# A change to a kernel

A Trainium2 kernel in Tile. Each change is traced through the code before it is run; then its result is given, and at the end why.

## The inputs

From the reference program:

~~~python
D_MODEL = 1024
BATCH = 1
SEQ = 1024
DEPTH = 1
CTX_LEN = 256
GRID_W = 64
D_RNN = 1024
N_LRU_BLOCKS = 16
LRU_BLOCK = D_RNN // N_LRU_BLOCKS
CONV_W = 4
LRU_C = 8.0
N_HEADS = 16
HEAD_DIM = 64
D_NA = N_HEADS * HEAD_DIM
WIN_R = 8
WIN_C = 16
QBLK_C = 16
KBLK_C = 32
ROPE_BASE = 10000.0
N_EXPERTS = 16
D_EXPERT = 2048
EC_CAPACITY = 2
IN_SIZES = (D_RNN, D_RNN, D_NA, D_NA, D_NA, D_MODEL, D_MODEL)
N_IN = sum(IN_SIZES)
EPS = 1e-6
NEG_INF = -1e30
kernel_name = 'hybrid_rglru_natten_ecmoe_dit_layer'
_drawn_inputs = setup_inputs
def setup_inputs(seed: int = 0) -> dict:
    key = jax.random.key(seed)
    ks = jax.random.split(key, 24)
    f32 = jnp.float32
    def nrm(k, shape, fan_in):
        return jax.random.normal(k, shape, f32) * (fan_in ** -0.5)
    def small(k, shape):
        return 0.02 * jax.random.normal(k, shape, f32)
    u = jax.random.uniform(ks[14], (DEPTH, 2, D_RNN), f32, minval=0.9, maxval=0.999)
    p = u ** (1.0 / LRU_C)
    lam = jnp.log(p) - jnp.log1p(-p)
    return {
        'x': jax.random.normal(ks[0], (BATCH, SEQ, D_MODEL), f32),
        'c': jax.random.normal(ks[1], (BATCH, D_MODEL), f32),
        'ctx': jax.random.normal(ks[2], (BATCH, CTX_LEN, D_MODEL), f32),
        'c_ctx': jax.random.normal(ks[3], (D_MODEL,), f32),
        'w_mod': nrm(ks[4], (DEPTH, D_MODEL, 6 * D_MODEL), D_MODEL),
        'b_mod': small(ks[5], (DEPTH, 6 * D_MODEL)),
        'w_in': nrm(ks[6], (DEPTH, D_MODEL, N_IN), D_MODEL),
        'b_in': small(ks[7], (DEPTH, N_IN)),
        'conv_w': nrm(ks[8], (DEPTH, CONV_W, D_RNN), CONV_W),
        'conv_b': small(ks[9], (DEPTH, D_RNN)),
        'lru_wa': nrm(ks[10], (DEPTH, 2, N_LRU_BLOCKS, LRU_BLOCK, LRU_BLOCK), LRU_BLOCK),
        'lru_ba': small(ks[11], (DEPTH, 2, D_RNN)),
        'lru_wi': nrm(ks[12], (DEPTH, 2, N_LRU_BLOCKS, LRU_BLOCK, LRU_BLOCK), LRU_BLOCK),
        'lru_bi': small(ks[13], (DEPTH, 2, D_RNN)),
        'lru_lambda': lam,
        'na_rpb': 0.1 * jax.random.normal(ks[15], (DEPTH, N_HEADS, 2 * WIN_R - 1, 2 * WIN_C - 1), f32),
        'w_proj_rnn': nrm(ks[16], (DEPTH, D_RNN, D_MODEL), D_RNN),
        'w_proj_na': nrm(ks[17], (DEPTH, D_NA, D_MODEL), D_NA),
        'w_out': nrm(ks[18], (DEPTH, D_MODEL, D_MODEL), D_MODEL),
        'w_router': nrm(ks[19], (DEPTH, D_MODEL, N_EXPERTS), D_MODEL),
        'w_exp_gate': nrm(ks[20], (DEPTH, N_EXPERTS, D_MODEL, D_EXPERT), D_MODEL),
        'w_exp_up': nrm(ks[21], (DEPTH, N_EXPERTS, D_MODEL, D_EXPERT), D_MODEL),
        'w_exp_down': nrm(ks[22], (DEPTH, N_EXPERTS, D_EXPERT, D_MODEL), D_EXPERT),
        'final_norm': 1.0 + small(ks[23], (D_MODEL,)),
    }
def setup_inputs(seed=0):
    import zlib
    import numpy as np
    out = dict(_drawn_inputs(seed))
    spreads = {}
    factors = {'lru_ba': 22.211, 'lru_bi': 8.0, 'na_rpb': 23.407, 'final_norm': 8.725}
    for name, (base, spread) in spreads.items():
        noise = np.random.default_rng([zlib.crc32(name.encode()), seed]).standard_normal(out[name].shape)
        drawn = base * np.exp(spread * noise) if base else spread * noise
        out[name] = __import__('jax').numpy.asarray(drawn.astype(out[name].dtype))
    for name, factor in factors.items():
        out[name] = (out[name] * factor).astype(out[name].dtype)
    return out
~~~

## The kernel

This version passes the check below. Parts that the changes do not touch are left out, as marked.

~~~python
from collections import deque
from itertools import chain, repeat
import numpy as np
import concourse.bacc as bacc
import concourse.bass as bass
import concourse.tile as tile
from concourse import mybir
from concourse.bass_utils import run_bass_kernel_spmd
from concourse.masks import make_identity
F32 = mybir.dt.float32
F32R = mybir.dt.float32r
I32 = mybir.dt.int32
# ... lines 13 to 18 left out
D = 1024
SEQ = 1024
CTX = 256
NT = SEQ + CTX
# ... lines 23 to 28 left out
BCOLS = 1408
# ... lines 30 to 48 left out
def raw(t, off, dims):
    return bass.AP(tensor=t.tensor, offset=t.offset + off, ap=dims)
class Stream:
# ... lines 52 to 61 left out
    def load(self, engine=None):
        while self.nload < len(self.chunks) and self.free:
# ... lines 64 to 67 left out
            dst = t if shape is None else t.rearrange("p (a b) -> p a b", a=shape[0])
            (engine or self.k.nc.sync).dma_start(dst, src)
            self.raws[i] = (t, slot)
            self.nload += 1
    def finish(self, engine=None):
        if self.pending:
            lo, x, hi, rslot = self.pending.popleft()
            (engine or self.lo_engine).tensor_sub(lo, x, hi)
            self.free.append(rslot)
    def split(self, most=9, defer=False, pieces=1):
        k = self.k
        most += self.nsplit
        while self.nsplit < min(self.nload, most) and self.chunks[self.nsplit][2] and self.pfree:
# ... lines 81 to 84 left out
            x, rslot = self.raws.pop(i)
            if pieces > 1:
# ... lines 87 to 90 left out
                self.free.append(rslot)
# ... lines 92 to 95 left out
            self.pending.append((lo, x, hi, rslot))
# ... lines 97 to 100 left out
    def release(self):
        for i in self.held:
            if i in self.raws:
                self.free.append(self.raws.pop(i)[1])
            if i in self.parts:
                self.pfree.append(self.parts.pop(i)[2])
# ... lines 107 to 111 left out
    def take(self, hold=False, most=9):
# ... lines 113 to 116 left out
        self.held.append(i)
# ... lines 118 to 124 left out
        hi, lo = self.take(hold, most)
        return hi.rearrange("p (k n) -> p k n", k=8), lo.rearrange("p (k n) -> p k n", k=8)
def weave(*gens):
    live = [[0.0, n, g] for n, g in enumerate(gens)]
# ... lines 129 to 135 left out
class Kernel:
    def __init__(self, tc, I, out, dbg=None):
        self.tc, self.nc, self.I, self.out, self.dbg = tc, tc.nc, I, out, dbg or {}
        self.hi_engine = "act"
    def hi_copy(self, hi, x):
        if self.hi_engine == "act":
            self.nc.scalar.copy(hi, x)
        else:
            self.nc.vector.tensor_copy(hi, x)
    def mm3(self, out, wh, wl, xh, xl, first, last):
        mm = self.nc.tensor.matmul
        mm(out, wh, xh, start=first, stop=False)
        mm(out, wh, xl, start=False, stop=False)
        mm(out, wl, xh, start=False, stop=last)
    def halves(self, part):
        return [self.hip2.tile([128, 2048], F32R, name=f"x{i}{part}").rearrange("p (k n) -> p k n", k=4)
                for i in range(2)]
    def pk(self, name, j=None, n=1):
# ... lines 154 to 157 left out
    def run(self):
        tc, nc = self.tc, self.nc
        P = self.pools = {}
        left = []
        def open_(name, side="left", **kw):
            cm = tc.tile_pool(name=name, side=side, **kw)
            pool = cm.__enter__()
            return pool, cm
        self.open_ = open_
        self.const, c0 = open_("const", bufs=1)
        self.dram, c1 = open_("dram", bufs=1, space=DRAM)
        self.hip, c2 = open_("hip", bufs=1)
        self.ringp, c3 = open_("ringp", bufs=1)
        dr = lambda name, shape: self.dram.tile(shape, F32, name=name)
        self.d_q = self.dram.tile([16, 128, SEQ], F32R, name="d_q")
        self.d_k = self.dram.tile([16, 128, NT], F32R, name="d_k")
# ... lines 174 to 180 stand in the diff
        self.d_xn2 = dr("d_xn2", [SEQ, D + 16])
        self.d_acc = dr("d_acc", [SEQ, D])
        self.stages()
        for c in (c3, c2, c1, c0):
            c.__exit__(None, None, None)
    def stages(self):
        self.setup()
        self.stage_qkv()
        self.stage_lru()
# ... lines 190 to 192 left out
    def setup(self):
        nc, c = self.nc, self.const
        I = self.I
        self.par = c.tile([128, NPK], F32, name="par")
        nc.scalar.dma_start(self.par, I["pk"])
# ... lines 198 to 202 left out
        def tiled(name, n, split):
            for i in range(n):
                W.append((I[name][i], None, split))
        for i in range(12):
            W.append((I["wqkv"][i], None, True))
        for i in range(16):
            W.append((I["wrnn"][i], None, True))
        for i in range(8):
            W.append((I["wpr"][i % 4], None, True))
        for h in range(2):
            for i in range(4):
                W.append((I["wpn"][i], None, True))
            for i in range(4):
                W.append((I["wout"][i], None, True))
        self.first_expert = len(W)
        wg, wu, wd = I["w_exp_gate"], I["w_exp_up"], I["w_exp_down"]
        for e in range(NEXP):
            for f in range(4):
                for w in (wg, wu):
                    for kh in range(2):
                        W.append((raw(w, e * D * DEXP + kh * 4 * 128 * DEXP + f * 512,
                                      [[DEXP, 128], [128 * DEXP, 4], [1, 512]]), (4,), True))
            for f2 in range(8):
                W.append((raw(wd, e * DEXP * D + f2 * 256 * D, [[D, 128], [128 * D, 2], [1, D]]), (2,), True))
# ... lines 227 to 229 left out
    def rstd(self, pool, ss, n):
        nc = self.nc
        v = pool.tile([128, n], F32, name="rs_v", tag="rs_v")
        nc.vector.tensor_scalar(v, ss, 1.0 / D, EPS, op0=ALU.mult, op1=ALU.add)
# ... lines 234 to 240 left out
        nc.vector.tensor_scalar(t, t, -0.5, 1.5, op0=ALU.mult, op1=ALU.add)
# ... lines 242 to 246 left out
    def strip(self, t, s, w=D):
        return raw(t, 8 * s * w, [[64 * w, 16], [w, 8], [1, w]])
    def unit(self, out, hi, lo, c0, tok, n, step=None):
        for k in range(8):
            self.mm3(out, hi[:, k, c0:c0 + 128], lo[:, k, c0:c0 + 128],
                     self.xh[:, k, tok:tok + n], self.xl[:, k, tok:tok + n], k == 0, k == 7)
            if step is not None:
                step()
    def stage_qkv(self):
        nc, I, S = self.nc, self.I, self.S
        ps, cps = self.open_("psq", bufs=1, space=PSUM)
        st, cst = self.open_("st0", bufs=1)
        wp, cwp = self.open_("wmp", side="right", bufs=1)
        x_t, wm = {}, []
        def load_x(t, eng):
            x_t[t] = st.tile([128, D], F32, name="xin", tag="xin", bufs=8)
            src = self.strip(I["x"], t) if t < 8 else I["ctx"][(t - 8) * 128:(t - 7) * 128, :]
            eng.dma_start(x_t[t], src)
        def load_wm(i):
            t = wp.tile([128, 2048], F32, name="wm", tag="wm", bufs=4)
            nc.sync.dma_start(t, I["wm"][i])
            wm.append(t)
# ... lines 269 to 274 left out
        cc = self.pk("c", 0, 16)
        sil = st.tile([128, 16], F32, name="sil")
        nc.scalar.activation(sil, cc, AF.Tanh, scale=0.5)
        nc.vector.scalar_tensor_tensor(sil, sil, 1.0, cc, op0=ALU.add, op1=ALU.mult)
# ... lines 279 to 304 left out
        def shifted(g, k):
# ... lines 306 to 308 left out
            nc.scalar.activation(r[:, :n * 128], pts.pop((g, k))[:, :n * 128], AF.Identity,
                                 scale=modc[:, k, 1, m:m + 1], bias=modc[:, k, 0, m:m + 1])
            filled[g, k] = r
        def fill(g, k):
# ... lines 313 to 316 left out
            r = filled.pop((g, k))
            nc.gpsimd.tensor_scalar(self.xh[:, k, cols], r[:, :n * 128], 1.0, 0.0, op0=ALU.mult, op1=ALU.add)
# ... lines 319 to 328 left out
        def split_wm(i):
            wh = wp.tile([128, 2048], F32R, name="wmh", tag="wmh", bufs=2)
            wl = wp.tile([128, 2048], F32R, name="wml", tag="wml", bufs=2)
            nc.scalar.copy(wh, wm[i])
# ... lines 333 to 336 left out
        def columns(h):
# ... lines 338 to 345 left out
            nc.vector.tensor_scalar(m[:, :, 1], m[:, :, 1], 1.0, None, op0=ALU.add)
        hat(0, wp.tile([128, 2, 512], F32, name="junk"))
        for i in range(8):
# ... lines 349 to 352 left out
            for k in range(8):
                ks = slice(k * 256, (k + 1) * 256)
                if i in parts:
                    for n, part in enumerate(parts[i]):
# ... lines 357 to 381 left out
        p, cp = self.open_("qkv", side="right", bufs=1)
        cos = p.tile([128, SEQ], F32, name="cos")
        sin = p.tile([128, SEQ], F32, name="sin")
# ... lines 385 to 390 left out
        nc.sync.dma_start(cos, I["cos"])
        nc.sync.dma_start(sin, I["sin"])
        bq8 = p.tile([128, 8], F32, name="bq8")
        nc.vector.tensor_scalar(bq8, self.pk("bq"), 0.125, None, op0=ALU.mult)
        def out_parts(dst, g, part, r, tok, n):
            hi = p.tile([128, 512], F32R, name="ohi", tag="ohi", bufs=3)
            nc.scalar.copy(hi[:, :n], r[:, :n])
            lo = p.tile([128, 512], F32R, name="olo", tag="olo", bufs=3)
            nc.vector.tensor_sub(lo[:, :n], r[:, :n], hi[:, :n])
            width = dst.shape[2]
            for h, o in ((hi, 0), (lo, 64)):
                nc.sync.dma_start(raw(dst.bitcast(F32), (g * 512 + o + part * 32) * width + tok,
                                      [[128 * width, 4], [width, 32], [1, n]]), h[:, :n].bitcast(F32))
        def mod_rows():
            ws = deque()
            def load(i):
                if i < 16:
                    ws.append(pl.tile([128, 2048], F32, name="wmr", tag="wmr", bufs=2))
                    nc.gpsimd.dma_start(ws[-1], I["wm"][8 + i])
# ... lines 410 to 413 left out
            for g in range(4):
                acc = pl.tile([128, D], F32, name="macc", tag="macc", bufs=2)
                rows = []
                for n in range(2):
                    rows.append(pl.tile([1, 512], F32, name="mrow", tag="mrow", bufs=2))
                    nc.sync.dma_start(rows[n], I["bmod"][g:g + 1, n * 512:(n + 1) * 512])
                for i in range(4):
# ... lines 421 to 423 left out
                    for k in range(1, 8):
                        nc.vector.scalar_tensor_tensor(a, w[:, k * 256:(k + 1) * 256], sil_c[:, k:k + 1], a,
                                                       op0=ALU.mult, op1=ALU.add)
# ... lines 427 to 430 left out
                for n in range(2):
# ... lines 432 to 438 left out
                    elif g == 2:
                        nc.vector.tensor_scalar(r, r, 1.0, None, op0=ALU.add)
                    nc.sync.dma_start(self.d_mod[g:g + 1, ns], r)
                    yield
        side = []
        def beside():
            for s in side:
                next(s, None)
        def rotary(which, g, hi, lo, tok, n, steps=(None, None), tags=("pq", "pq")):
            ab = []
            for x in range(2):
                pm = ps.tile([128, 512], F32, name=tags[x], tag=tags[x], bufs=4 if tags[x] == "pq" else 2)
                self.unit(pm[:, :n], hi, lo, x * 128, tok, n, steps[x])
                r = p.tile([128, 512], F32, name="qr", tag=f"qr{x}", bufs=2)
                if which == "q":
                    nc.scalar.activation(r[:, :n], pm[:, :n], AF.Identity, scale=0.125,
                                         bias=bq8[:, 2 * g + x:2 * g + x + 1])
                else:
                    nc.scalar.activation(r[:, :n], pm[:, :n], AF.Identity, bias=self.pk("bk", 2 * g + x))
                ab.append(r)
                beside()
            a, b = ab
            if tok < SEQ:
                cs, sn = cos[:, tok:tok + n], sin[:, tok:tok + n]
                t1 = p.tile([128, 512], F32, name="t1", tag="t1", bufs=2)
                t2 = p.tile([128, 512], F32, name="t2", tag="t2", bufs=2)
                nc.vector.tensor_mul(t1, a, cs)
                nc.gpsimd.tensor_mul(t2, b, sn)
                nc.vector.tensor_mul(a, a, sn)
                nc.gpsimd.tensor_mul(b, b, cs)
# ... lines 469 to 471 left out
            dst = self.d_q if which == "q" else self.d_k
            out_parts(dst, g, 0, a, tok, n)
            out_parts(dst, g, 1, b, tok, n)
# ... lines 475 to 477 left out
        for g in range(4):
            hi, lo = S.take8(most=0 if g == 0 else 9)
            if g == 0:
# ... lines 481 to 500 left out
                cst.__exit__(None, None, None)
                pl, cpl = self.open_("qkvl", bufs=1)
                bv = pl.tile([128, D], F32, name="bv")
                nc.gpsimd.dma_start(bv, raw(I["bv"], 0, [[0, 128], [1, D]]))
                side = [mod_rows()]
                rotary("k", 0, hi, lo, 1024, 256)
            else:
                for tok in (0, 512):
                    rotary("q", g, hi, lo, tok, 512)
                hi, lo = S.take8()
                for tok, n in ((0, 512), (512, 512), (1024, 256)):
                    rotary("k", g, hi, lo, tok, n)
            hi, lo = S.take8()
            for t2 in range(5):
# ... lines 515 to 521 left out
                o = pl.tile([128, 2, 256], F32, name="vo", tag="vo", bufs=4)
                nc.vector.tensor_add(o, pm, bv[:, None, g * 256:(g + 1) * 256].to_broadcast([128, 2, 256]))
                nc.sync.dma_start(raw(self.d_v, 2 * t2 * 128 * D + g * 256, [[D, 128], [128 * D, 2], [1, 256]]), o)
                beside()
        for s in side:
            for _ in s:
                pass
        cps.__exit__(None, None, None)
        cpl.__exit__(None, None, None)
        cp.__exit__(None, None, None)
    def softplus_neg(self, pool):
        nc = self.nc
        lam = self.pk("lam")
        n = 16
        t = pool.tile([128, NT], F32, name="xc", tag="xc", bufs=1)
# ... lines 537 to 540 left out
        nc.vector.tensor_scalar(z, e, 2.0, None, op0=ALU.add)
# ... lines 542 to 545 left out
        for m in (15, 13, 11, 9, 7, 5, 3, 1):
            nc.vector.tensor_mul(acc, acc, z2)
            nc.vector.tensor_scalar(acc, acc, 1.0 / m, None, op0=ALU.add)
        nc.vector.tensor_mul(acc, acc, z)
        nc.vector.tensor_scalar(a, lam, -1.0, 0.0, op0=ALU.mult, op1=ALU.max)
        nc.vector.scalar_tensor_tensor(acc, acc, 2.0, a, op0=ALU.mult, op1=ALU.add)
        cneg = self.const.tile([128, n], F32, name="cneg")
        cpos = self.const.tile([128, n], F32, name="cpos")
        nc.vector.tensor_scalar(cneg, acc, -4.0, None, op0=ALU.mult)
        nc.vector.tensor_scalar(cpos, acc, 4.0, None, op0=ALU.mult)
        return cneg, cpos
# ... lines 557 to 565 stand in the diff
            v = self.par[:, _cols[a][0]:_cols[b][1]]
            nc.vector.tensor_scalar(v, v, 0.5, None, op0=ALU.mult)
        lwr = [(last, first)[i].tile([128, 4, 128], F32, name=f"lwr{i}") for i in range(2)]
        for t in lwr:
            nc.gpsimd.memset(t, 0.0)
        lat, ctx = slice(CTX, NT), slice(0, CTX)
        T = {}
        def proj():
            done, ntg = 0.0, 0
# ... lines 575 to 577 left out
            def inputs(j):
# ... lines 579 to 581 left out
                for b in range(2):
                    nc.scalar.dma_start(lw[b * 64:(b + 1) * 64, :, b * 64:(b + 1) * 64], I["lw"][j, b * 64:(b + 1) * 64])
                hi, lo = both()
                xr = first.tile([128, 1286], F32, name="xr", tag="xr", bufs=1)
# ... lines 586 to 588 left out
                for tok, n in ((1024, 256), (0, 512), (512, 512)):
                    pm = ps.tile([128, 512], F32, name="pp", tag="pp", bufs=8)
                    self.unit(pm[:, :n], hi, lo, 0, tok, n)
                    done += 2.6 * n / 256
                    yield done
                    if tok == SEQ:
                        o, i_ = xr[:, 2:258], pm[:, :n]
                    else:
                        s0 = tok // 128
                        o = xr[:, 261:1285].rearrange("p (r s c) -> p s r c", r=16, s=8)[:, s0:s0 + 4]
                        i_ = pm.rearrange("p (s r c) -> p s r c", s=4, r=16)
                    nc.scalar.activation(o, i_, AF.Identity, bias=self.pk("bxr", j))
                T["xr", j] = xr
                assert j < 2 or ("tail", j - 2) in T
                g = last.tile([128, SEQ], F32, name="gel", tag="gel", bufs=2)
                for tok in (0, 512):
                    pm = ps.tile([128, 512], F32, name="pp", tag="pp", bufs=8)
                    self.unit(pm, hi, lo, 128, tok, 512)
                    done += 5.2
                    yield done
                    nc.vector.tensor_scalar(g[:, tok:tok + 512], pm, self.pk("byg", j), None, op0=ALU.add)
                nc.scalar.activation(g, g, AF.Gelu_apprx_tanh)
                T["gel", j] = g
            def gates(j):
                nonlocal done, ntg
                hi, lo = both()
                for c0, bias, dst in ((0, "bgr", self.d_tgr), (128, "bgn", self.d_tgn)):
                    for tok in (0, 512):
                        pm = ps.tile([128, 512], F32, name="pp", tag="pp", bufs=8)
                        self.unit(pm, hi, lo, c0, tok, 512)
                        done += 5.2
                        yield done
                        if j == 7 and ntg == 28:
                            o = lwr[0].rearrange("p a b -> p (a b)")
                        elif ntg % 3 == 2 and j < 7 or ntg == 29:
                            o = last.tile([128, 512], F32, name="tg", tag="tg", bufs=1)
                        else:
# ... lines 626 to 632 stand in the diff
            (nc.vector if j == 7 else nc.gpsimd).tensor_add(M[0][:, lat], M[0][:, lat], M[1][:, lat])
            while ("gel", j) not in T:
                done += 1
                yield done
            g = T.pop(("gel", j))
            T["tail", j] = True
# ... lines 639 to 645 stand in the diff
            done = 20.0
            yield done
            hsum = None
            for j in range(9):
                if j == 8:
                    yield from tail(7, hsum, done, step)
                    return
                step = STEPS if j < 7 else HURRY
                while ("xr", j) not in T:
                    done += 1
                    yield done
                xr = T.pop(("xr", j))
                lw = lwr[j % 2]
                lwh = first.tile([128, 4, 128], F32R, name="lwh", tag="lwh", bufs=1)
                lwl = first.tile([128, 4, 128], F32R, name="lwl", tag="lwl", bufs=1)
                nc.scalar.copy(lwh, lw)
                nc.vector.tensor_sub(lwl, lw, lwh)
                xc = first.tile([128, NT], F32, name="xc", tag="xc", bufs=1)
                w = [self.pk("convw", i * 8 + j) for i in range(4)]
                for o, x0, n in ((ctx, 0, CTX), (lat, 259, SEQ)):
                    nc.gpsimd.tensor_scalar(xc[:, o], xr[:, x0:x0 + n], w[0], self.pk("convb", j),
                                            op0=ALU.mult, op1=ALU.add)
                    for i in range(1, 4):
                        nc.vector.scalar_tensor_tensor(xc[:, o], xr[:, x0 + i:x0 + i + n], w[i], xc[:, o],
                                               op0=ALU.mult, op1=ALU.add)
                T["conv", j] = True
                xch = first.tile([128, NT], F32R, name="xch", tag="xch", bufs=1)
                nc.scalar.copy(xch, xc)
                xcl = first.tile([128, NT], F32R, name="xcl", tag="xcl", bufs=1)
# ... lines 675 to 680 left out
                A, TI, M = [], [], []
                for d in range(2):
                    col = d * 8 + j
                    cn, cpz = cneg[:, col:col + 1], cpos[:, col:col + 1]
                    tr = first.tile([128, NT], F32, name="tr", tag="tr", bufs=1)
                    ti = p.tile([128, NT], F32, name="ti", tag="ti", bufs=2)
                    for i, o in enumerate((tr, ti)):
                        for c0, n in ((0, 512), (512, 512), (1024, 256)):
# ... lines 689 to 691 left out
                            nc.scalar.activation(o[:, c0:c0 + n], pg[:, :n], AF.Tanh, scale=0.5,
                                                 bias=self.pk(("lba", "lbi")[i], col))
                        done += step[1]
                        yield done
                    a = p.tile([128, NT], F32, name="a", tag="a", bufs=2)
                    m = p.tile([128, NT], F32, name="m", tag="m", bufs=2)
                    nc.scalar.activation(a, tr, AF.Exp, scale=cn, bias=cn)
                    nc.scalar.activation(m, tr, AF.Tanh, scale=cpz, bias=cpz)
                    nc.vector.scalar_tensor_tensor(ti, ti, 1.0, xc, op0=ALU.add, op1=ALU.mult)
# ... lines 701 to 703 left out
                    nc.vector.scalar_tensor_tensor(m, tr, 1.0, m, op0=ALU.add, op1=ALU.mult)
                    yield done
                    A.append(a)
                    TI.append(ti)
                    M.append(m)
                for d in range(2):
                    nc.scalar.activation(M[d], M[d], AF.Sqrt, scale=0.25)
                yield done
                hs = []
                for d in range(2):
                    nc.vector.tensor_mul(TI[d], TI[d], M[d])
                    a, b, h = A[d], TI[d], M[d]
                    if d == 0:
                        nc.vector.tensor_tensor_scan(h, a, b, 0.0, op0=ALU.mult, op1=ALU.add)
                    else:
                        nc.vector.tensor_tensor_scan(h[:, ctx][:, ::-1], a[:, ctx][:, ::-1], b[:, ctx][:, ::-1], 0.0,
                                                     op0=ALU.mult, op1=ALU.add)
                        nc.vector.tensor_tensor_scan(h[:, lat][:, ::-1], a[:, lat][:, ::-1], b[:, lat][:, ::-1],
                                                     h[:, 0:1], op0=ALU.mult, op1=ALU.add)
                    done += step[3]
                    yield done
# ... lines 725 to 733 stand in the diff
        nc, I, S = self.nc, self.I, self.S
        self.hip2, self.c_hip2 = self.open_("hip2", side="right", bufs=1)
        p, cp = self.open_("attn", side="right", bufs=1)
        po, cpo = self.open_("attno", side="right", bufs=1)
        pk, cpk = self.open_("attnk", side="right", bufs=1)
        pb, cpb = self.open_("attnb", side="right", bufs=1)
        pl, cpl = self.open_("attnl", side="right", bufs=1)
        ps, cps = self.open_("psa", bufs=1, space=PSUM)
        L = {}
# ... lines 743 to 766 stand in the diff
                return 256, 0, 512, ((256, 0, 256), (512, SEQ, 256)), (0, 1, 8, 9)
            if s == 7:
                return 256, 896, 512, ((256, SEQ, 256), (512, 6 * 128, 256)), (8, 9, 6, 7)
            return 256, 256, 640, ((256, SEQ, 256), (512, (s - 1) * 128, 384)), (8, 9, s - 1, s, s + 1)
        units = [(pr, s, i) for pr in range(8) for s in range(8) for i in range(2)]
        state = {}
        def score(n):
            pr, s, i = units[n]
            h = 2 * pr + i
# ... lines 776 to 779 left out
            for a, k0, m in segs:
                for part in range(2):
                    nc.tensor.matmul(sp[:, a:a + m], q[:, s * 128:(s + 1) * 128], ks[part][:, k0:k0 + m],
                                     start=part == 0, stop=part == 1)
            e = p.tile([128, 640], F32, name="e", tag="e", bufs=5)
            mx = p.tile([128, 4], F32, name="mx", tag="mx", bufs=6)
            nc.vector.tensor_tensor_reduce(e[:, :w], sp[:, c0:c0 + w], b[:, b0:b0 + w], 1.0, -3.0e38,
                                           op0=ALU.add, op1=ALU.max, accum_out=mx[:, 0:1])
            nc.vector.tensor_scalar(mx[:, 1:2], mx[:, 0:1], -1.0, None, op0=ALU.mult)
            state[n] = [e, mx]
        def expo(n):
            w = keys(units[n][1])[2]
            e, mx = state[n]
            nc.scalar.activation(e[:, :w], e[:, :w], AF.Exp, bias=mx[:, 1:2], accum_out=mx[:, 2:3])
        def scale(n):
            pr, s, i = units[n]
# ... lines 796 to 799 left out
        def turn(n):
            pr, s, i = units[n]
# ... lines 802 to 807 left out
            nc.scalar.copy(et[:, :w], pt[:, :w])
            state[n] = et
        def values(n):
            first = n % 2 == 1
            if not first:
# ... lines 813 to 815 left out
            pr, s, i = units[n]
            if first and s % 4 == 0:
                L["pv"] = ps.tile([128, 512], F32, name="pv", tag="pv", bufs=1)
            pv = L["pv"]
            v = L["v", pr]
            tiles = keys(s)[4]
            for c, t in enumerate(tiles):
                if (c < 3) != first:
                    continue
                for j in range(2):
                    nc.tensor.matmul(pv[j * 64:(j + 1) * 64, (s % 4) * 128:(s % 4 + 1) * 128],
                                     v[:, t, j * 64:(j + 1) * 64], state[n - 1 + j][:, c * 128:(c + 1) * 128],
                                     start=c == 0, stop=c == len(tiles) - 1)
            if first:
                return
            del state[n - 1], state[n]
            if s % 4 == 3:
                hi = po.tile([128, 512], F32R, name="yoh", tag="yoh", bufs=1)
                nc.scalar.copy(hi, pv)
# ... lines 835 to 860 stand in the diff
                    values(n - 5)
                    done += 0.6
                if 0 <= n - 3 < N:
                    turn(n - 3)
                    done += 0.5
                if n < N:
                    expo(n)
                yield done
                if 0 <= n - 1 < N:
                    scale(n - 1)
        def project():
# ... lines 872 to 902 stand in the diff
                        j = 2 * i + x
                        xs = slice(x * 128, (x + 1) * 128)
                        tg = tgs.pop((hf, j))
                        fetch_gate(hf + (j + 1) // 8, (j + 1) % 8)
                        pm = ps.tile([128, 512], F32, name="pr", tag="pr", bufs=1)
                        for k in range(8):
                            self.mm3(pm, hi[:, k, xs], lo[:, k, xs], yh[k // 4][:, k % 4], yl[k // 4][:, k % 4],
                                     k == 0, k == 7)
                            if k % 2 == 1:
                                done += 0.8 * f
# ... lines 913 to 929 stand in the diff
        for i in range(2):
# ... lines 931 to 937 stand in the diff
        nc, I, S = self.nc, self.I, self.S
        self.sel, self.c_sel = self.open_("select", side="right", bufs=1)
        rt, self.c_route = self.open_("route", side="right", bufs=1)
        self.rt = rt
        p, cp = self.open_("merge", bufs=1)
        mix, c_mix = self.open_("mix", side="right", bufs=1)
        ps, cps = self.open_("psm", bufs=1, space=PSUM)
        wr = self.par[:, _cols["wr"][0]:_cols["wr"][1]].rearrange("p (k e) -> p k e", k=8)
        room = self.sel.tile([128, 2048], F32, name="sel")
# ... lines 947 to 951 left out
        self.An = p.tile([16, SEQ], F32, name="An")
# ... lines 953 to 959 left out
        nc.gpsimd.dma_start(wide[:, :256].rearrange("p (i n) -> p i n", i=2), I["tiles"])
# ... lines 961 to 963 left out
        nc.gpsimd.dma_start(mr, raw(self.d_mod, D, [[128, 16], [1, 128]]))
# ... lines 965 to 968 left out
        def router(step):
            pt = ps.tile([128, 16], F32, name="pa", tag="pa", bufs=1)
            if step == 0:
# ... lines 972 to 974 left out
                nc.vector.tensor_reduce(wsh, wr2.rearrange("p k e -> p e k"), axis=AX.X, op=ALU.add)
# ... lines 976 to 979 left out
        def load_x(s, eng):
            xts[s] = p.tile([128, D + 16], F32, name="xt", tag="xt", bufs=4)
            eng.dma_start(xts[s][:, :D], self.strip(I["x"], s))
        def load_row(i):
            name = ("g1", "sh2", "sc2")[i]
            rows[name] = p.tile([128, D], F32, name=f"row_{name}")
            nc.scalar.dma_start(rows[name], raw(self.d_mod, i * D, [[0, 128], [1, D]]))
        def add_up(s, i2, pm, eng):
# ... lines 988 to 990 left out
            given("dve", 0.7 + 0.7 * (eng is nc.vector))
            eng.tensor_add(xts[s][:, ns], xts[s][:, ns], r)
# ... lines 993 to 998 left out
        def roots(s, n):
            v, y, t = (p.tile([128, n], F32, name=f"rs{i}", tag=f"rs{i}_{n}", bufs=2) for i in range(3))
            nc.vector.scalar_tensor_tensor(v, ss[:, s:s + n, 0], EPS, ss[:, s:s + n, 1], op0=ALU.add, op1=ALU.add)
# ... lines 1002 to 1005 left out
        def roots_b(s):
            n, v, y, t = roots2.pop(s)
# ... lines 1008 to 1012 left out
            nc.vector.tensor_scalar(t, t, -0.5, 1.5, op0=ALU.mult, op1=ALU.add)
# ... lines 1014 to 1018 left out
        def turn_x(s, i2):
# ... lines 1020 to 1024 left out
            nc.scalar.copy(xT[s][:, 4 * i2:4 * i2 + 4], pt)
            given("pe", 0.45)
        pls = {}
        def logits(s, i2):
            if i2 == 0:
                pls[s] = ps.tile([128, 16], F32, name="pl", tag="pl", bufs=1)
# ... lines 1031 to 1033 left out
            if i2 == 1:
                nc.scalar.copy(aff[:, s], pls.pop(s))
        def softmax(s):
            a = aff[:, s]
            m = p.tile([128, 4], F32, name="sm", tag="sm", bufs=2)
            nc.vector.scalar_tensor_tensor(a, a, rstds[s], cst, op0=ALU.mult, op1=ALU.add)
            nc.vector.tensor_reduce(m[:, 0:1], a, axis=AX.X, op=ALU.max)
            nc.vector.tensor_scalar(m[:, 1:2], m[:, 0:1], -1.0, None, op0=ALU.mult)
            nc.scalar.activation(a, a, AF.Exp, bias=m[:, 1:2], accum_out=m[:, 2:3])
            sm[s] = m
        sm = {}
        def softmax_b(s):
            a, m = aff[:, s], sm.pop(s)
# ... lines 1047 to 1057 left out
        def store(s):
            nc.gpsimd.tensor_copy(xts[s][:, D:], aff[:, s])
            nc.gpsimd.dma_start(self.strip(self.d_xn2, s, D + 16), xts.pop(s))
        w = [some(128) for i in range(2)]
        pair, both = some(256), some(256)
        def turn_an(s):
            pt = ps.tile([16, 128], F32, name="pa", tag="pa", bufs=1)
            nc.tensor.transpose(pt, aff[:, s], self.ident)
            nc.scalar.copy(self.An.rearrange("e (r s c) -> e s r c", r=16, s=8)[:, s],
                           pt.rearrange("e (r c) -> e r c", r=16))
        halves, copies = {}, {}
# ... lines 1069 to 1071 left out
        def turn_b(s):
            pt = ps.tile([128, 128], F32, name="pa", tag="pa", bufs=1)
            nc.tensor.transpose(pt, copies.pop(s).rearrange("p a b -> p (a b)"), self.ident)
            halves[s] = rt.tile([128, 128], F32, name="half", tag="half")
            for h in (slice(0, 64), slice(64, 128)):
                nc.scalar.copy(halves[s][h, :64], pt[h, h])
# ... lines 1078 to 1085 left out
        def ordered(x, y, ds):
            for n, d in enumerate(ds):
# ... lines 1088 to 1105 left out
        def sorted_pair(s, out):
            half = halves.pop(s)
# ... lines 1108 to 1181 left out
        def fetch(n):
            if n < 16:
                hf, j = divmod(n, 8)
                for name, src in (("tgl", self.d_tgn), ("m1", self.d_m1)):
                    pre[n, name] = mix.tile([128, 512], F32, name=name, tag=name, bufs=2)
                    nc.sync.dma_start(pre[n, name], src[j, :, hf * 512:(hf + 1) * 512])
        def mixed(hf, n, hi, lo, x, mh, ml):
            yh, yl = self.yn[hf]
# ... lines 1190 to 1192 left out
            def part(pm, ks, x):
# ... lines 1194 to 1216 left out
        def product(pm, i, t, hi, lo, mh, ml, ks=range(8)):
# ... lines 1218 to 1223 left out
        for hf in range(2):
# ... lines 1225 to 1285 left out
        for t in range(4):
            s = 4 + t
            for i in range(4):
# ... lines 1289 to 1292 left out
                if t == i == 0:
                    first = [ps.tile([128, 512], F32, name="mm", tag="mm", bufs=4) for u in range(3)]
# ... lines 1295 to 1373 left out
    def stage_route(self, ps, a, A):
# ... lines 1375 to 1379 left out
        self.tok = rt.tile([128, 8, 2], BF16, name="tok")
# ... lines 1381 to 1413 left out
    def stage_experts(self):
        nc, I, S, rt = self.nc, self.I, self.S, self.rt
# ... lines 1416 to 1427 left out
        def expert_list(e):
# ... lines 1429 to 1431 left out
            pl = ps.tile([128, 2], F32, name="pt", tag="pt", bufs=2)
            for t in range(8):
                nc.tensor.matmul(pl, oh[:, t], self.tok[:, t], start=t == 0, stop=t == 7)
            part = p.tile([128, 1], F32, name="part", tag="part", bufs=1)
# ... lines 1436 to 1471 left out
        for e in range(NEXP):
            xh, xl, gate = X.pop(e)
            hh = p.tile([128, 16, 128], F32R, name="hh", tag="hh", bufs=1)
            hl = p.tile([128, 16, 128], F32R, name="hl", tag="hl", bufs=1)
# ... lines 1476 to 1509 left out
            po = ps.tile([128, D], F32, name="po", tag="po", bufs=1)
# ... lines 1511 to 1557 left out
    def stage_final(self, p, po, gate, g2):
# ... lines 1559 to 1588 left out
        ys = {}
# ... lines 1590 to 1611 left out
def body(tc, I, out, dbg=None):
# ... lines 1613 to 1638 left out
def _bias_rows(rpb):
# ... lines 1640 to 1642 left out
    for r in range(16):
        rs = min(max(r - 4, 0), 8)
        dr = slice(rs - r + 7, rs - r + 15)
# ... lines 1646 to 1656 left out
def prep(x, c, ctx, c_ctx, w_mod, b_mod, w_in, b_in, conv_w, conv_b, lru_wa, lru_ba, lru_wi, lru_bi, lru_lambda,
         na_rpb, w_proj_rnn, w_proj_na, w_out, w_router, w_exp_gate, w_exp_up, w_exp_down, final_norm):
    A = lambda t: np.asarray(t)
# ... lines 1660 to 1671 left out
    pk = {
# ... lines 1673 to 1703 left out
def kernel(**inputs):
    ins = prep(**inputs)
    nc = bacc.Bacc("TRN2", target_bir_lowering=False, num_devices=1)
    I = {n: nc.dram_tensor(n, a.shape, mybir.dt.from_np(a.dtype), kind="ExternalInput").ap() for n, a in ins.items()}
# ... lines 1708 to 1712 left out
~~~

## The check

Each version is built for the chip and then run in the instruction-level simulator with its race detector on. The run must end, and the outputs must be finite and agree with the reference within bounds. A version can fail by a data race, a semaphore race, a deadlock, NaN or inf, wrong values, a read of memory that it has not written, or a refusal by the build. The simulator fills memory that was never written with NaN and refuses most reads of bytes that still belong to an earlier tile. Tile gives a tile its slot at its first write; tiles of one tag take their slots in the order in which the code first writes them, while other ready work may be reordered; a deadlock over slots is found when the kernel is built. The race detector takes semaphore waits and drains, with what follows from them, as order. Queue order serves between TensorE's matmuls and transposes, except in the row-tile case below; on another engine it does not order a compute instruction's write after an earlier compute instruction's read, whatever the distance. It also counts as data races, when nothing orders them, two engines on one PSUM bank and 32-partition quadrant, reads included; two matmuls from different row tiles of one tiling mode into one bank and quadrant; and two Pool instructions in which different Q7 cores both read or both write the same 16 partitions, the cores being counted from each operand's start partition. A wait on an engine's compute instruction covers its earlier compute instructions. Most reads of SBUF or PSUM bytes last written under another tensor's name are refused, padding included.

## Change 1, to the kernel above

~~~diff
--- before.py
+++ after.py
@@ -174,7 +174,7 @@
         self.d_v = dr("d_v", [10, 128, D])
         self.d_tgr = dr("d_tgr", [8, 128, SEQ])
         self.d_tgn = dr("d_tgn", [8, 128, SEQ])
-        self.d_yr = dr("d_yr", [8, 128, SEQ])
+        self.d_yr = [self.dram.tile([8, 128, SEQ], F32R, name="d_yr" + part) for part in "hl"]
         self.d_yn = [self.dram.tile([8, 128, SEQ], F32R, name="d_yn" + part) for part in "hl"]
         self.d_m1 = dr("d_m1", [8, 128, SEQ])
         self.d_mod = dr("d_mod", [4, D])
@@ -557,9 +557,9 @@
     def stage_lru(self):
         nc, I, S = self.nc, self.I, self.S
         tgp, ctg = self.open_("tgp", side="right", bufs=1)
-        first, cfirst = self.open_("lru1", side="right", bufs=1)
         p, cp = self.open_("lru2", side="right", bufs=1)
         last, clast = self.open_("lru3", side="right", bufs=1)
+        first, cfirst = self.open_("lru1", side="right", bufs=1)
         ps, cps = self.open_("psl", bufs=1, space=PSUM)
         cneg, cpos = self.softplus_neg(first)
         for a, b in (("lba", "lbi"), ("bgr", "bgn")):
@@ -626,7 +626,7 @@
                             o = tgp.tile([128, 512], F32, name="tg", tag="tg", bufs=2)
                         ntg += 1
                         nc.scalar.activation(o, pm, AF.Tanh, scale=0.5, bias=self.pk(bias, j))
-                        nc.sync.dma_start(dst[j, :, tok:tok + 512], o)
+                        nc.gpsimd.dma_start(dst[j, :, tok:tok + 512], o)
             for kind, j in LRU_ORDER:
                 yield from (inputs(j) if kind == "in" else gates(j))
         def tail(j, M, done, step):
@@ -639,7 +639,12 @@
             gv = g.rearrange("p (s r c) -> p s r c", s=8, r=16)
             hv = M[0][:, lat].rearrange("p (r s c) -> p s r c", r=16, s=8)
             nc.vector.tensor_mul(gv, gv, hv)
-            (nc.scalar if j == 7 else nc.sync).dma_start(self.d_yr[j], g)
+            hi, lo = M[1][:, :SEQ].bitcast(F32R), g.bitcast(F32R)
+            eng, que = (nc.vector, nc.scalar) if j == 7 else (nc.gpsimd, nc.gpsimd)
+            nc.scalar.copy(hi, g)
+            eng.tensor_sub(lo, g, hi)
+            for d, t in zip(self.d_yr, (M[1][:, :SEQ], g)):
+                que.dma_start(d[j].bitcast(F32), t)
             done += step[4]
             yield done
         def chain():
@@ -725,9 +730,9 @@
                 hsum = M
         weave(proj(), chain())
         cps.__exit__(None, None, None)
+        cfirst.__exit__(None, None, None)
         clast.__exit__(None, None, None)
         cp.__exit__(None, None, None)
-        cfirst.__exit__(None, None, None)
         ctg.__exit__(None, None, None)
         self.c_xn.__exit__(None, None, None)
     def stage_attn(self):
@@ -743,24 +748,26 @@
         def load_head(h):
             if h >= HEADS:
                 return
-            pool = pk if h % 4 < 2 else pl
+            pool = pl if h % 4 < 2 else pk
             q = pool.tile([128, SEQ], F32R, name="q", tag="q", bufs=2)
-            nc.gpsimd.dma_start(q, self.d_q[h])
+            nc.sync.dma_start(q.bitcast(F32), self.d_q[h].bitcast(F32))
             ks = []
             for part in range(2):
                 t = pool.tile([128, NT], F32R, name=f"k{part}", tag=f"k{part}", bufs=2)
-                nc.gpsimd.dma_start(t, raw(self.d_k, (h * 128 + part * 64) * NT, [[0, 2], [NT, 64], [1, NT]]))
+                for x in range(2):
+                    nc.sync.dma_start(t[x * 64:(x + 1) * 64].bitcast(F32),
+                                      self.d_k[h, part * 64:(part + 1) * 64].bitcast(F32))
                 ks.append(t)
             L["h", h] = (q, ks)
         def load_v(h):
             if h < HEADS:
                 v = (po if h % 4 else pb).tile([128, 10, 128], F32, name="v", tag="v")
-                (nc.sync if h else nc.gpsimd).dma_start(v, raw(self.d_v, (h // 2) * 128, [[D, 128], [128 * D, 10], [1, 128]]))
+                nc.sync.dma_start(v, raw(self.d_v, (h // 2) * 128, [[D, 128], [128 * D, 10], [1, 128]]))
                 L["v", h // 2] = v
         def load_bias(h):
             if h < HEADS:
-                b = (po if h % 3 == 2 else pb).tile([128, BCOLS], F32, name="bias", tag=f"bias{h % 3}")
-                (nc.gpsimd if h < 2 else nc.sync).dma_start(b, self.I["bias"][h])
+                b = (pb if h % 4 < 2 else po).tile([128, BCOLS], F32, name="bias", tag=f"bias{h % 4}")
+                nc.sync.dma_start(b, self.I["bias"][h])
                 L["b", h] = b
         def keys(s):
             if s == 0:
@@ -835,26 +842,33 @@
                 lo = po.tile([128, 512], F32R, name="yol", tag="yol", bufs=1)
                 nc.vector.tensor_sub(lo, pv, hi)
                 for d, t in zip(self.d_yn, (hi, lo)):
-                    nc.sync.dma_start(d[pr, :, (s // 4) * 512:(s // 4 + 1) * 512].bitcast(F32), t.bitcast(F32))
+                    nc.gpsimd.dma_start(d[pr, :, (s // 4) * 512:(s // 4 + 1) * 512].bitcast(F32), t.bitcast(F32))
         def attend():
             done = 0.0
             load_head(0)
+            load_bias(0)
             load_head(1)
-            load_bias(0)
             load_bias(1)
             load_v(0)
             N = len(units)
             for n in range(N + 6):
                 if n < N:
                     h = units[n][0] * 2 + 2
+                    if n % 16 == 2:
+                        load_head(h)
+                    if n % 16 == 4:
+                        load_bias(h)
+                        load_bias(h + 1)
+                    if n % 16 == 6:
+                        load_head(h + 1)
                     if n % 16 == 8:
-                        load_head(h)
-                        load_bias(h)
                         load_v(h)
-                    if n % 16 == 10:
-                        load_head(h + 1)
-                    if n % 16 == 15:
-                        load_bias(h + 1)
+                    if n == N - 10:
+                        cpl.__exit__(None, None, None)
+                        cpb.__exit__(None, None, None)
+                        self.ring2, self.c_ring2 = self.open_("ring2", bufs=1)
+                    if n == N - 1:
+                        self.yn = {0: self.fetch_y(0)}
                     score(n)
                     done += 0.55
                 if 0 <= n - 5 <= N:
@@ -872,31 +886,25 @@
             done = 5.0
             yield done
             f = 1.75
-            yts = {}
-            def fetch(m):
-                if m < 16:
-                    hf, j = divmod(m, 8)
-                    yts[m] = p.tile([128, 512], F32, name="yt", tag="yt", bufs=3)
-                    nc.sync.dma_start(yts[m], self.d_yr[j, :, hf * 512:(hf + 1) * 512])
+            def fetch(hf):
+                ys = []
+                for part, d in zip("hl", self.d_yr):
+                    ys.append(self.halves(part))
+                    for i, t in enumerate(ys[-1]):
+                        nc.sync.dma_start(t.bitcast(F32), raw(d.bitcast(F32), i * 4 * 128 * SEQ + hf * 512,
+                                                              [[SEQ, 128], [128 * SEQ, 4], [1, 512]]))
+                return ys
             tgs = {}
             def fetch_gate(hf, j):
                 if hf < 2:
                     tgs[hf, j] = p.tile([128, 512], F32, name="tgl", tag="tgl", bufs=2)
                     nc.sync.dma_start(tgs[hf, j], self.d_tgr[j, :, hf * 512:(hf + 1) * 512])
             fetch_gate(0, 0)
-            for m in range(3):
-                fetch(m)
             for hf in range(2):
                 cs = slice(hf * 512, (hf + 1) * 512)
-                yh, yl = self.halves("h"), self.halves("l")
-                for j in range(8):
-                    yt = yts.pop(8 * hf + j)
-                    th, tl = yh[j // 4][:, j % 4], yl[j // 4][:, j % 4]
-                    nc.gpsimd.tensor_scalar(th, yt, 1.0, 0.0, op0=ALU.mult, op1=ALU.add)
-                    nc.gpsimd.tensor_sub(tl, yt, th)
-                    fetch(8 * hf + j + 3)
-                    done += 2.0
-                    yield done
+                yh, yl = fetch(hf)
+                done += 12.0
+                yield done
                 for i in range(4):
                     hi, lo = S.take8()
                     for x in range(2):
@@ -913,17 +921,13 @@
                                 yield done
                         m = po.tile([128, 512], F32, name="m1", tag="m1", bufs=2)
                         nc.vector.scalar_tensor_tensor(m, tg, 1.0, pm, op0=ALU.add, op1=ALU.mult)
-                        nc.sync.dma_start(self.d_m1[j, :, cs], m)
+                        nc.gpsimd.dma_start(self.d_m1[j, :, cs], m)
                         done += 2.0 * f
                         yield done
         weave(attend(), project())
         cps.__exit__(None, None, None)
-        cpl.__exit__(None, None, None)
-        cpb.__exit__(None, None, None)
         cpk.__exit__(None, None, None)
         cpo.__exit__(None, None, None)
-        self.ring2, self.c_ring2 = self.open_("ring2", bufs=1)
-        self.yn = {0: self.fetch_y(0)}
         cp.__exit__(None, None, None)
     def fetch_y(self, hf):
         ys = [], []
@@ -931,7 +935,8 @@
             for part, (d, y) in enumerate(zip(self.d_yn, ys)):
                 name = f"ring2{2 * i + part}"
                 t = self.ring2.tile([128, 2048], F32R, name=name, tag=name).rearrange("p (k n) -> p k n", k=4)
-                self.nc.gpsimd.dma_start(t, raw(d, i * 4 * 128 * SEQ + hf * 512, [[SEQ, 128], [128 * SEQ, 4], [1, 512]]))
+                self.nc.sync.dma_start(t.bitcast(F32), raw(d.bitcast(F32), i * 4 * 128 * SEQ + hf * 512,
+                                                           [[SEQ, 128], [128 * SEQ, 4], [1, 512]]))
                 y.append(t)
         return ys
     def stage_merge(self):
~~~

### Trace

1. The hunks, in the diff's order.
 - `d_yr` becomes two F32R DRAM tiles, `d_yrh` and `d_yrl`, each [8,128,SEQ].
 - `lru1` is opened after `lru3` and closed first.
 - The tg stores move from sync to gpsimd.
 - `tail` splits g into hi (in M[1]) and lo (in g) and issues two stores.
 - `load_head` swaps pl and pk and loads on sync through F32 bitcasts; k comes as two 64-partition copies.
 - v and bias loads go to sync. Bias uses tags 0 to 3, with 0 and 1 in pb and 2 and 3 in po.
 - The `d_yn` stores move to gpsimd.
 - `attend` loads at n%16 of 2, 4, 6 and 8, closes pl and pb at N-10, opens `ring2` there, and calls `fetch_y(0)` at N-1.
 - `project` fetches the split halves directly, and tag `yt` goes.
 - The m1 stores move to gpsimd.
 - `fetch_y` goes to sync through bitcasts.

2. LRU pool order. The right stack is tgp, lru2, lru3, lru1, and the exits are lru1, lru3, lru2, tgp. That is last in, first out. The sizes do not change. `softplus_neg(first)` comes after the open, and so do `lwr` and the later tiles.

3. `tail`, order of accesses. Could `nc.scalar.copy(hi, g)` destroy M[1] while it is needed? The add reads `M[1][:, lat]` (256..1279), the multiply reads M[0], and then hi covers M[1] 0..1023. The copy follows both in the code, so Tile gives it a wait on the Pool or Vector read. The scan that took `h[:, 0:1]` is earlier still. `tensor_sub(lo, g, hi)` writes g over itself with identical element positions and follows the copy's read of g. Both stores follow. Closed by tile tracking.

4. `tail`, slots. Tag m has bufs=2, so M[1] is now held until its store lands. The call of `tail` for j-1 is in left-out lines, but the old code already read M[0] and M[1] there, so it had to precede the next m tiles. The added accesses sit in the same call, before its closing yield. Gel: `T["tail", j] = True` and the new statements have no yield between them, so the assert in `inputs` still means that both stores are traced before gel j+2. The new wait points to earlier instructions, so no cycle forms.

5. `tail`, operands. Pool reads SBUF F32 and F32R and writes F32R; the old `tensor_sub(tl, yt, th)` did the same. Neither operand is PSUM. The stores pair F32 with F32: `M[1][:, :SEQ]` and g against `d[j].bitcast(F32)`. The Trainium skill's DMA page states that a float32r destination always casts and that a cast is SWDGE only. The j=7 store is on scalar (HWDGE), and the bitcast makes it castless.

6. Who writes `d_yrh` and `d_yrl` before `project`? j=0..7 each write [128,1024] of both, all rows. `fetch(hf)` reads offset i*4*128*SEQ + hf*512 with dims [SEQ,128],[128*SEQ,4],[1,512]. For i=1, hf=1 the last block index is 7 and the columns are 512..1023, inside bounds. The target from `halves` is [128,4,512], whose partition is dim 0. `yh[k // 4][:, k % 4]` is block k, as before. The second `fetch` rewrites the x tiles with bufs=1 and waits for hf=0 matmuls traced earlier; their weights were loaded earlier on sync too. Values: hi plus lo of the same g, as the removed Pool code formed.

7. `load_head` contents. d_k[h] has rows 0..63 hi and 64..127 lo. The old source repeated 64 rows twice through a zero step; the two new copies put the same rows at partitions 0..63 and 64..127, so the whole tile is written. q is 128 by 1024. All sides are F32 views, legal on sync. Could the build refuse an F32R matmul operand that a DMA filled through an F32 view? The bytes were already rounded when `ohi` and `olo` were written as F32R. The Trainium skill does not say that such a producer is refused; this stays an unknown and no fault is shown.

8. Head slots. Heads 0 and 1 are in pl, 2 and 3 in pk, two slots each. Trip n=2 loads head 2 and n=6 head 3; their first scores are n=16 and 17. At n=18 head 4 takes head 0's pl slot, last scored at n=14. At n=22 head 5 takes head 1's, last scored at n=15. At n=98 head 14 goes to pk, whose head 10 finished at n=94. At n=114 h=16 returns at the guard, as do bias and v if HEADS is 16. Bias 4 and 5 at n=20 take tags read last at n=14 and 15. v for head 4 at n=24 goes to pb; values(16), which ends pair 0, ran at n=21.

9. Early close at n=118. Is anything in pl or pb still to be read? pl holds heads 12 and 13, scored at n<=111. pb holds biases 12 and 13, likewise, and v for head 12 (12%4=0), read by `values` for units 96..111. The second part of unit 111 is values(112), because `state[n - 1]` and the first/second split pair odd n with the next call; it runs at loop n=117. The close comes before `score(118)`. Heads, biases and v of pair 7 are in pk and po. Closed by one trip.

10. Pool stacks. pl then pb are the top of the right stack. `ring2` opens left while `psa` is open and `psa` exits first. `stage_qkv` exits `psq` before the later left pool `qkvl` and builds, so PSUM and SBUF stacks are separate.

11. Space. po gains one bias tag: 1408*4 = 5632 B. p loses `yt`: 3*2048 = 6144 B. pl is 2*(4096+5120+5120) = 28672 B and pb is 5120+11264 = 16384 B, so 45056 B are freed against ring2's 4*8192 = 32768 B. The peak falls by 512 B. It fits wherever the old one did.

12. `fetch_y(0)` at n=127. It reads columns 0..511 of all eight pairs. Pair 7, s=3 is units 118 and 119, completed by values(120) at loop n=125, where `n - 5` = 120. Both `d_yn` stores are traced there, two trips before the fetch. Store on gpsimd and load on sync are ordered by the DRAM tile's dependency, a completion wait and not queue order. The bitcast inside `raw` keeps tracking, as `out_parts` already relies on for d_q and d_k. The second half is read only by a later call.

13. Queues. Sync now carries heads, biases, v, gates, y halves and weights. Each wait for data or a slot is on an instruction traced earlier. gpsimd takes the tg, yn and m1 stores, each after its ACT or Vector producer, and for j < 7 the `d_yrh` and `d_yrl` stores, after ACT's copy and Pool's `tensor_sub`. `tgs` still has two slots and the same calls.

14. Weighing. The riskiest accesses are v[6] against the close at n=118, closed by values(112) at n=117, and the `d_yn` read at n=127, closed by the store at n=125. The remaining doubt is the builder's attitude to F32-view loads under F32R matmuls. The forecast is a pass.

Verdict before the run: it passes the check (chance of passing: 80 in 100).

### Result

The version passed the check. It also gave the right result on a Trainium2 chip.

## Why change 1 passed

A near version was refused by the build:

~~~text
ValueError: Not enough space for pool "ring2" with 32 kb per partition, max_allocated=0 in MemoryType.SB. There was 28.75 kb per partition left
  Pool allocated at kernel.py:164
  line 1715, in kernel: body(tc, I, out)
  line 1619, in body: Kernel(tc, I, out, dbg).run()
  line 185, in run: c.__exit__(None, None, None)
~~~

From that version to this one:

~~~diff
--- before.py
+++ after.py
@@ -864,6 +864,7 @@
                     if n % 16 == 8:
                         load_v(h)
-                    if n == N - 15:
+                    if n == N - 10:
                         cpl.__exit__(None, None, None)
+                        cpb.__exit__(None, None, None)
                         self.ring2, self.c_ring2 = self.open_("ring2", bufs=1)
                     if n == N - 1:
@@ -926,5 +927,4 @@
         weave(attend(), project())
         cps.__exit__(None, None, None)
-        cpb.__exit__(None, None, None)
         cpk.__exit__(None, None, None)
         cpo.__exit__(None, None, None)
~~~

The place where this could most easily break is the early opening of `ring2`. It needs four tags of 8192 B (32768 B) per partition while `attn`, `attno` and `attnk` are still open.

The near version closed only `cpl` at `n == N - 15`. The build refused it: 32 kb wanted, 28.75 kb left. `pl` is 28672 B, so about 768 B lay free besides it.

The added `cpb.__exit__(None, None, None)` frees 5120 + 2*5632 = 16384 B more. By that sum 44.75 kb are left, and `ring2` fits. The deciding rule, enough room per partition left for the pool, comes from the message.

`pb` holds pair 6's `v`, which `values(112)` reads at n=117. `if n == N - 10` closes at n=118, after that read has been written; pair 7's `v` (14 % 4 = 2) is in `po`. Closing `pb` at n=113 would have come before those reads; that was not run.

The fetch at n=127 reads `d_yn` columns 0..511, whose last store is written at n=125. The passing run and the chip run agree with this.

The trace in hindsight. Step 11 decides it. Recounted, step 11 holds: `pl` 28672 B plus `pb` 16384 B is 45056 B, against 32768 B; without `pb` the near version's message shows the shortfall. Step 9 holds: `values(112)` runs at n=117 and the close is at n=118. Step 12's trips 125 and 127 are also right.

Step 4 rests on left-out lines for where `tail` is called, step 9 on the left-out shift of n in `values`, and steps 6 and 13 assume weight loads on sync that are partly unprinted. The result settles step 7's doubt: the builder accepts F32R matmul operands filled through `bitcast(F32)` views here.

To carry over. When a pool is opened earlier, inside a loop, add up in bytes what is still open at that trip, and check that each pool closed to make room has had its last read written, including reads by delayed pipeline stages such as `values(n - 5)`.
